# A change to a kernel

A Trainium2 kernel in raw Bass. Each change is traced through the code before it is run; then its result is given, and at the end why.

## The inputs

From the reference program:

~~~python
D_MODEL = 1024
BATCH = 1
SEQ = 512
DEPTH = 2
HEAD_DIM = 64
DIFF_HEADS = 4
DIFF_QK_W = DIFF_HEADS * 2 * HEAD_DIM
DIFF_V_W = DIFF_HEADS * 2 * HEAD_DIM
DIL_HEADS = 8
DIL_W = DIL_HEADS * HEAD_DIM
DIL_PATTERNS = ((128, 1), (512, 4), (2048, 16))
HGRN_HEADS = 4
HGRN_DK = 128
HGRN_DV = 128
HGRN_K_W = HGRN_HEADS * HGRN_DK
HGRN_V_W = HGRN_HEADS * HGRN_DV
HGRN_CHUNK = 64
N_BRANCH = 3
D_FF = 2816
Q_BLOCK = 128
NORM_EPS = 1e-6
N_ALIBI = DIFF_HEADS + DIL_HEADS
ALIBI_A_IDX = (0, 3, 6, 9)
ALIBI_B_IDX = (1, 2, 4, 5, 7, 8, 10, 11)
IN_SIZES = (DIFF_QK_W, DIFF_QK_W, DIFF_V_W, DIL_W, DIL_W, DIL_W,
            HGRN_K_W, HGRN_K_W, HGRN_K_W, HGRN_V_W, HGRN_V_W, N_BRANCH * D_MODEL)
D_IN = sum(IN_SIZES)
kernel_name = "hybrid_diffattn_dilated_hgrn2_gated_encoder"
_drawn_inputs = setup_inputs
def setup_inputs(seed: int = 0) -> dict:
    key = jax.random.key(seed)
    ks = jax.random.split(key, 24)
    f32 = jnp.float32
    dense = lambda k, shape, fan_in: jax.random.normal(k, shape, f32) * fan_in ** -0.5
    gain = lambda k, shape: 1.0 + 0.02 * jax.random.normal(k, shape, f32)
    return {
        "x": jax.random.normal(ks[0], (BATCH, SEQ, D_MODEL), f32),
        "ffn1_norm": gain(ks[1], (DEPTH, D_MODEL)),
        "ffn1_w_gate": dense(ks[2], (DEPTH, D_MODEL, D_FF), D_MODEL),
        "ffn1_w_up": dense(ks[3], (DEPTH, D_MODEL, D_FF), D_MODEL),
        "ffn1_w_down": dense(ks[4], (DEPTH, D_FF, D_MODEL), D_FF),
        "mix_norm": gain(ks[5], (DEPTH, D_MODEL)),
        "w_in": dense(ks[6], (DEPTH, D_MODEL, D_IN), D_MODEL),
        "diff_lambda_q1": 0.1 * jax.random.normal(ks[7], (DEPTH, HEAD_DIM), f32),
        "diff_lambda_k1": 0.1 * jax.random.normal(ks[8], (DEPTH, HEAD_DIM), f32),
        "diff_lambda_q2": 0.1 * jax.random.normal(ks[9], (DEPTH, HEAD_DIM), f32),
        "diff_lambda_k2": 0.1 * jax.random.normal(ks[10], (DEPTH, HEAD_DIM), f32),
        "diff_subln": gain(ks[11], (DEPTH, 2 * HEAD_DIM)),
        "hgrn_lower_bounds": 0.1 * jax.random.normal(ks[12], (DEPTH, HGRN_K_W), f32),
        "hgrn_norm": gain(ks[13], (DEPTH, HGRN_DV)),
        "w_branch_a": dense(ks[14], (DEPTH, DIFF_V_W, D_MODEL), DIFF_V_W),
        "w_branch_b": dense(ks[15], (DEPTH, DIL_W, D_MODEL), DIL_W),
        "w_branch_c": dense(ks[16], (DEPTH, HGRN_V_W, D_MODEL), HGRN_V_W),
        "w_out": dense(ks[17], (DEPTH, D_MODEL, D_MODEL), D_MODEL),
        "ffn2_norm": gain(ks[18], (DEPTH, D_MODEL)),
        "ffn2_w_gate": dense(ks[19], (DEPTH, D_MODEL, D_FF), D_MODEL),
        "ffn2_w_up": dense(ks[20], (DEPTH, D_MODEL, D_FF), D_MODEL),
        "ffn2_w_down": dense(ks[21], (DEPTH, D_FF, D_MODEL), D_FF),
        "final_norm": gain(ks[22], (D_MODEL,)),
    }
def setup_inputs(seed=0):
    import zlib
    import numpy as np
    out = dict(_drawn_inputs(seed))
    spreads = {}
    factors = {'ffn1_norm': 3.486,
     'diff_lambda_q2': 5.358,
     'diff_subln': 17.19,
     'hgrn_norm': 22.664,
     'ffn2_norm': 5.394,
     'final_norm': 7.98,
     'hgrn_lower_bounds': 3.149}
    for name, (base, spread) in spreads.items():
        noise = np.random.default_rng([zlib.crc32(name.encode()), seed]).standard_normal(out[name].shape)
        drawn = base * np.exp(spread * noise) if base else spread * noise
        out[name] = __import__('jax').numpy.asarray(drawn.astype(out[name].dtype))
    for name, factor in factors.items():
        out[name] = (out[name] * factor).astype(out[name].dtype)
    return out
~~~

## The kernel

This version passes the check below. Parts that the changes do not touch are left out, as marked.

~~~python
import concourse.bass as bass
from concourse import mybir
import numpy as np
F32 = mybir.dt.float32
F32R = mybir.dt.float32r
U8 = mybir.dt.uint8
BF16 = mybir.dt.bfloat16
ALU = mybir.AluOpType
ACT = mybir.ActivationFunctionType
AX = mybir.AxisListType
DEPTH, D, SEQ, DFF = 2, 1024, 512, 2816
P = 128
KD = D // P
KF = DFF // P
TT_ = SEQ // P
# ... lines 16 to 20 left out
CS = 64
NC = SEQ // CS
LEVELS = (32, 16, 8, 4, 2, 1)
F_CAP = 43.6
SCALE = 64 ** -0.5
BASE = 1152
UW = 896
# ... lines 28 to 34 stand in the diff
C_P6 = 128
CH = 196
G_FFN1, G_MIX, G_FFN2, G_SUB, G_HG, LB, OMLB, NLAM, NPAR = 0, 8, 16, 24, 25, 26, 30, 34, 36
def build(nc, xT, wgu, wdn, wproj, wmerge, wout, gains, final_g, lb_raw, lam_in, ident_c, masks_c,
# ... lines 39 to 41 left out
    with ctx:
        def at(name, words, offset, dt=F32):
            return nc.alloc_sbuf_tensor_at(name, [P, words], dt, offset=BASE + offset)
        def tiles(t, n=SEQ):
            return t[:, :].rearrange("p (a n) -> p a n", n=n)
        KB = 1024
# ... lines 48 to 52 left out
        HB = 80 * KB
        h = tiles(at("h", KD * SEQ, HB))
        ZB = 96 * KB
        zs = lambda s: ZB + 2 * KB * s
        z = tiles(at("z", 52 * SEQ, ZB))
        CB = zs(52)
        SB = CB + 6 * KB
        mask_f = tiles(at("mask_f", len(LEVELS) * P, zs(40)), P)
        act_hi = tiles(at("act_hi", KF * SEQ, zs(0), F32R))
        act_lo = tiles(at("act_lo", KF * SEQ, zs(22), F32R))
        silu_g = tiles(at("silu_g", 2 * SEQ, zs(44)))
        act_f = tiles(at("act_f", 2 * SEQ, zs(46)))
# ... lines 65 to 85 stand in the diff
        v_st = at("v_st", SEQ, SB + 11 * KB)
        v_tok = at("v_tok", SEQ, SB + 13 * KB)
        nf = tiles(at("nf", 2 * SEQ, HB))
        kk = tiles(at("kk", 2 * SEQ, HB + 4 * KB))
        ln1 = tiles(at("ln1", 2 * SEQ, HB + 8 * KB))
        gg = tiles(at("gg", 2 * SEQ, HB + 12 * KB))
        xy = [nf, ln1]
        run = tiles(at("run", 2 * SEQ, zs(36)))
        qk64 = tiles(at("qk64", 4 * SEQ, zs(38)))
        k_sum = at("k_sum", SEQ, zs(42))
        og_t = at("og_t", SEQ, zs(43))
        qkl = [tiles(at(f"qkl{b}", 2 * SEQ, zs(44 + 2 * b))) for b in range(2)]
        q_far = tiles(at("q_far", 6 * P, zs(48)), P)
        hq = at("hq", SEQ, zs(50))
        hi_st = at("hi_st", SEQ, zs(51))
        AT_ = at("AT", 5 * SEQ, SB)
        AT = tiles(AT_)
        ATd = tiles(AT_, SEQ + P)[:, :, 0:P]
        i_tok = at("i_tok", SEQ, SB + 10 * KB)
# ... lines 105 to 108 left out
        masks = tiles(at("masks", len(LEVELS) * SEQ, CB + 1 * KB, U8))
# ... lines 110 to 116 left out
        tot, ttot = small[:, 80:96], small[:, 96:104]
        fin_g = small[:, 104:112]
        lbr, lbt, lamp = small[:, 112:120], small[:, 120:132], small[:, 132:152]
        bank = [ctx.enter_context(nc.psum_tensor(f"bank{b}", [P, SEQ], F32)) for b in range(8)]
# ... lines 121 to 127 stand in the diff
        raw_in = [ctx.enter_context(nc.semaphore(f"raw_in{s}")) for s in range(4)]
        att = {b: {n: ctx.enter_context(nc.semaphore(f"{n}_{b}")) for n in
# ... lines 130 to 136 stand in the diff
            sp.dma_start(small[:, 104:112], final_g[:, :]).then_inc(X.par_in, 16)
            sp.dma_start(h[:, :, :], xT.rearrange("(k p) n -> p k n", p=P)).then_inc(X.x_in, 16)
            def chunk(l, base, i, c, src, row, words):
                n = l * CH + (base + c) + i * 4
                sp.wait_ge(X.lo_done, n + 1)
                sp.dma_start(raw[:, c, 0:words], src[bass.ds(row, 1), :, :].rearrange("a p n -> (a p) n"))\
# ... lines 143 to 170 left out
            sp.wait_ge(X.out_done, 16 * KD)
        @block.gpsimd
        def _(pool):
            pool.sem_inc(X.lo_done, 4)
            def split(l, base, i, c, words):
                n = l * CH + (base + c) + i * 4
                pool.wait_ge(raw_in[c], loaded(l, base, i, c))
# ... lines 178 to 182 left out
                nc.gpsimd.tensor_tensor(lo, w, hi.bitcast(F32), ALU.subtract).then_inc(X.lo_done, 1)
# ... lines 184 to 206 left out
        def _(pe):
# ... lines 208 to 210 left out
            mm = nc.tensor.matmul
            def block_products(dst, c, blocks, xh, xl, start, stop):
                for b, k in blocks:
                    w1, w2 = w_hi[:, c % 2, b * P:(b + 1) * P], w_lo[:, c % 2, b * P:(b + 1) * P]
                    first, last = start and b == blocks[0][0], stop and b == blocks[-1][0]
# ... lines 216 to 219 left out
            def weights(l, base, i, c, lag):
                n = l * CH + (base + c) + i * 4
                pe.wait_ge(X.lo_done, n + 5)
                if lag:
                    pe.wait_ge(X.prod_taken, n + 5 - lag)
            def phase_start(l, base):
                pe.wait_ge(X.prod_taken, l * CH + base + 4)
                pe.nop(nofuse=True)
            xh, xl = (lambda k: x_hi[:, k, :]), (lambda k: x_lo[:, k, :])
            def product(l, base, i, c, dst, lag=4):
                weights(l, base, i, c, lag)
                block_products(dst, c, [(k, k) for k in range(KD)], xh, xl, True, True)\
                    .then_inc(X.chunk_done, 1)
# ... lines 233 to 249 left out
            def norm(nu):
                pe.wait_ge(X.sq_ready, nu * KD + KD)
                token_sums(lambda k: h_sq[:, k, :], KD, bank[7]).then_inc(X.n_stat, 1)
# ... lines 253 to 275 left out
            def scores(a, u):
                pe.wait_ge(a["out"], u + 1)
                pe.wait_ge(a["stage"], u + 1)
# ... lines 279 to 288 left out
            mm(bank[7][:, 0:4], ones[0:64, :], lamp[0:64, 8:12], start=True, stop=True).then_inc(X.pre_exp, 1)
            with pe.Fori(0, DEPTH) as l:
                norm(l * 3)
                ffn(l, 0)
                norm(l * 3 + 1)
# ... lines 294 to 330 stand in the diff
                            pe.wait_ge(X.od_taken, u * 4 + (a - 1))
                        for b in range(4):
                            if a != b:
                                rhs = q_far[:, far[a, b], :] if (a, b) in far else qk64[:, int(a > b), sl(b)]
# ... lines 335 to 352 stand in the diff
                phase_start(l, C_P3)
                pe.wait_ge(X.hg_out, l * 4 + 4 + 1)
                pe.nop(nofuse=True)
                with pe.Fori(0, 4) as i:
                    u = l * 4 + i
                    scores(A, u)
                    product(l, C_P3, i, 0, bank[0], lag=2)
                    merge(l, C_P3, i, 1, bank[2], bank[3], yc_hi, yc_lo)
                    pe.wait_ge(A["vtok"], u + 1)
                    for t in range(TT_):
                        pe.wait_ge(A["pd"], u * 4 + (t + 1))
                        if t >= 2:
                            pe.wait_ge(A["pt"], u * 4 + (t - 1))
                        transposes(bank[6 + t % 2], S[:, 0, t, :]).then_inc(A["tr"], 1)
                    product(l, C_P3, i, 2, bank[1], lag=2)
                    pe.wait_ge(A["pt"], u * 4 + 4)
# ... lines 369 to 371 left out
                    m.then_inc(A["pv"], 1)
                    merge(l, C_P3, i, 3, bank[2], bank[3], yc_hi, yc_lo)
                    pe.wait_ge(A["osq"], u + 1)
                    token_sums(lambda k: o_sq[:, :], 1, bank[5]).then_inc(A["st"], 1)
                    pe.wait_ge(A["rc"], u + 1)
                    spread(bank[7]).then_inc(A["bc"], 1)
                B = att["b"]
                phase_start(l, C_P4)
                pe.wait_ge(A["out"], l * 4 + 4 + 1)
                pe.nop(nofuse=True)
                with pe.Fori(0, 2) as i:
                    for r in range(2):
                        u = l * 4 + i * 2 + r
                        scores(B, u)
                        merge(l, C_P4, i, 2 * r, bank[0], bank[1], ya_hi, ya_lo)
                        pe.wait_ge(B["vtok"], u + 1)
                        for g in range(8):
                            pe.wait_ge(B["pd"], u * 8 + (g + 1))
                            if g >= 2:
                                pe.wait_ge(B["pt"], u * 8 + (g - 1))
                            transposes(bank[6 + g % 2], S[:, g // 4, g % 4, :]).then_inc(B["tr"], 1)
                        for m_ in range(2):
# ... lines 394 to 400 stand in the diff
                phase_start(l, C_P5)
                pe.wait_ge(B["out"], l * 4 + 4 + 1)
                pe.nop(nofuse=True)
                with pe.Fori(0, 2) as i:
                    for c in range(4):
                        merge(l, C_P5, i, c, bank[2 * (c % 2)], bank[2 * (c % 2) + 1], yb_hi, yb_lo)
                phase_start(l, C_P6)
                pe.wait_ge(X.m_ready, l + 1)
                pe.nop(nofuse=True)
                with pe.Fori(0, 2) as i:
                    for c in range(4):
                        weights(l, C_P6, i, c, 4)
                        block_products(bank[c], c, [(k, k) for k in range(KD)], lambda k: m_hi[:, k, :],
                                       lambda k: m_lo[:, k, :], True, True).then_inc(X.chunk_done, 1)
# ... lines 415 to 418 left out
        def _(act):
            A_ = nc.scalar.activation
# ... lines 421 to 431 left out
            def norm(nu):
                for k in range(KD):
                    act.wait_ge(X.h_upd, nu * KD + (k + 1))
                    A_(h_sq[:, k, :], h[:, k, :], ACT.Square).then_inc(X.sq_ready, 1)
                act.wait_ge(X.n_ms, nu + 1)
                A_(rt, ms, ACT.Sqrt).then_inc(X.n_rt, 1)
            def halves(nx):
                for k in range(KD):
                    act.wait_ge(X.xf_ready, nx * KD + (k + 1))
                    A_(x_hi[:, k, :], x_f[:, k % 2, :], ACT.Copy).then_inc(X.xhi_ready, 1)
            def ffn(l, s):
                with act.Fori(0, KF // 2) as i:
                    for v in range(2):
                        n = l * CH + (GU[s] + 2 * v) + i * 4
                        act.wait_ge(X.chunk_done, n + 3)
                        act.wait_ge(X.prod_taken, n + 2)
                        A_(silu_g[:, v, :], bank[2 * v][:, :], ACT.Silu).then_inc(X.silu_done, 1)
            def take(l, base, i, c, slot):
                n = l * CH + (base + c) + i * 4
                act.wait_ge(X.chunk_done, n + 3)
                act.nop(nofuse=True)
                A_(z[:, bass.ds(slot, 1), :].rearrange("p a n -> p (a n)"), bank[c][:, :], ACT.Copy)\
                    .then_inc(X.prod_taken, 1)
            def gate(l, base, i, c, b, count):
                n = l * CH + (base + c) + i * 4
                act.wait_ge(X.chunk_done, n + 3)
                act.wait_ge(X.gate_done, count + 1)
                A_(gate_t[:, :], bank[b][:, :], ACT.Tanh, scale=0.5).then_inc(X.gate_ready, 1)
            def stage(dst, slot):
                return A_(dst[:, :], z[:, bass.ds(slot, 1), :].rearrange("p a n -> p (a n)"), ACT.Copy)
            def attention_in(a, u, tables, qkv):
                act.wait_ge(a["ttr"], u * 8 + 1)
                for m, row in enumerate(tables):
                    act.dma_start(bias[:, m, :], bias_c[bass.ds(row, 1), :, :].rearrange("a p n -> (a p) n"))\
                        .then_inc(a["tbl"], 16)
                act.wait_ge(a["sc"], u * 8 + 1)
                act.nop(nofuse=True)
                for dst, slot in zip((q_st, k_st, v_st), qkv):
                    stage(dst, slot)
                act.drain().then_inc(a["stage"], 1)
                act.wait_ge(a["vt"], u + 1)
                A_(v_tok[:, :], bank[6][:, :], ACT.Copy).then_inc(a["vtok"], 1)
                for g in range(8):
                    act.wait_ge(a["ttr"], u * 8 + (g + 1) + 1)
                    A_(S[:, g // 4, g % 4, :], S[:, g // 4, g % 4, :], ACT.Exp, bias=neg_max[:, g:g + 1],
                       scale=-1.0, accum_out=p_sum[:, g:g + 1]).then_inc(a["exp"], 1)
            def p_columns(a, u, n, g, dst):
                t = g % 4
                act.wait_ge(a["tr"], u * n + (g + 1))
                A_(dst[:, :, t * P:(t + 1) * P], bank[6 + g % 2][:, :].rearrange("p (k n) -> p k n", n=P),
                   ACT.Copy).then_inc(a["pt"], 1)
            with act.Fori(0, DEPTH) as l:
                norm(l * 3)
                halves(l * 3)
                ffn(l, 0)
                norm(l * 3 + 1)
# ... lines 488 to 503 stand in the diff
                    act.drain()
# ... lines 505 to 554 stand in the diff
                        p_columns(A, u, 4, t, pT_a)
                    act.wait_ge(A["pv"], u + 1)
                    A_(o_sq[:, :], bank[4][:, :], ACT.Square)
                    A_(o_f[:, :], bank[4][:, :], ACT.Copy)
                    act.drain().then_inc(A["osq"], 1)
                    gate(l, C_P3, i, 3, 2, l * 24 + i * 2 + 1)
                    act.wait_ge(A["ms"], u + 1)
                    A_(rt, ms, ACT.Sqrt).then_inc(A["rt"], 1)
                B = att["b"]
                act.wait_ge(A["out"], l * 4 + 4 + 1)
                act.wait_ge(X.prod_taken, l * CH + (C_P4 + 4))
                act.nop(nofuse=True)
                with act.Fori(0, 2) as i:
                    for r in range(2):
# ... lines 569 to 578 stand in the diff
                act.dma_start(h[:, :, :], h_save.rearrange("(k p) n -> p k n", p=P)).then_inc(X.h_back, 16)
                with act.Fori(0, 2) as i:
                    for c in range(4):
                        gate(l, C_P5, i, c, 2 * (c % 2), l * 24 + i * 4 + (16 + c))
# ... lines 583 to 587 left out
        def _(dve):
            V = nc.vector
            dve.sem_inc(X.prod_taken, 4)
            dve.sem_inc(X.lev_taken, 2)
# ... lines 592 to 632 left out
            dve.sem_inc(X.h_upd, KD)
# ... lines 634 to 638 left out
            def inverse_rms(width, stat, done_ms, rt_in, done_rc, nu, ready):
                dve.wait_ge(ready, nu + 1)
                V.tensor_scalar(ms, stat[:, 0:4], 1.0 / width, EPS, ALU.mult, ALU.add).then_inc(done_ms, 1)
                dve.wait_ge(rt_in, nu + 1)
                V.reciprocal(rs, rt).then_inc(done_rc, 1)
            def norm(nu, g0):
                inverse_rms(D, bank[7], X.n_ms, X.n_rt, X.n_rc, nu, X.n_stat)
                dve.wait_ge(X.n_bc, nu + 1)
                for k in range(KD + 1):
                    if k < KD:
                        V.scalar_tensor_tensor(x_f[:, k % 2, :], h[:, k, :], par[:, g0 + k:g0 + k + 1],
                                               bank[6][:, :], ALU.mult, ALU.mult).then_inc(X.xf_ready, 1)
                    if k >= 1:
                        dve.wait_ge(X.xhi_ready, nu * KD + k)
# ... lines 653 to 655 left out
            def ffn(l, s):
                with dve.Fori(0, KF // 2) as i:
                    for v in range(2):
# ... lines 659 to 663 left out
                        dve.drain().then_inc(X.prod_taken, 2)
# ... lines 665 to 670 left out
                with dve.Fori(0, KD // 2) as i:
                    for v in range(2):
# ... lines 673 to 677 left out
                        dve.drain().then_inc(X.prod_taken, 2)
            def take(l, base, i, c, b, slot):
                n = l * CH + (base + c) + i * 4
                dve.wait_ge(X.chunk_done, n + 3)
                dve.nop(nofuse=True)
                V.tensor_copy(z[:, bass.ds(slot, 1), :].rearrange("p a n -> p (a n)"), bank[b][:, :])\
                    .then_inc(X.prod_taken, 1)
            def gated_sum(l, base, i, c, b, count, j, how):
                dve.wait_ge(X.gate_ready, count + 1)
                dve.wait_ge(X.chunk_done, l * CH + (base + c + 3) + i * 4)
# ... lines 688 to 690 left out
                dve.drain().then_inc(X.prod_taken, 1)
# ... lines 692 to 703 left out
            def row_max(a, u, tables):
                dve.wait_ge(a["tbl"], (u + 1) * (16 * tables))
                for g in range(8):
# ... lines 707 to 709 left out
                    V.tensor_tensor_reduce(out=S[:, m, t, :], in0=bank[4 + g % 2][:, :],
                                           in1=bias[:, m if tables == 2 else 0, 384 - t * P:384 - t * P + SEQ],
                                           scale=-SCALE, scalar=3.0e38, op0=ALU.add, op1=ALU.min,
# ... lines 713 to 717 left out
            def split(hi, lo, src):
                V.tensor_copy(hi, src)
                dve.drain()
                V.tensor_tensor(lo, src, hi.bitcast(F32), ALU.subtract)
            tile_of = lambda t, j: t[:, bass.ds(j, 1), :].rearrange("p a n -> p (a n)")
            with dve.Fori(0, DEPTH) as l:
                V.tensor_copy(par, par2[:, bass.ds(l * NPAR, NPAR)])
                dve.drain()
# ... lines 726 to 737 stand in the diff
                    V.tensor_scalar(nf[:, :, :], f2, -1.0, F_CAP, ALU.mult, ALU.min)
                    dve.drain().then_inc(X.hg_nf, 1)
                    dve.wait_ge(X.hg_ln, u + 1)
                    V.tensor_tensor(nf[:, :, :], nf[:, :, :], ln1[:, :, :], ALU.subtract)
                    V.tensor_tensor(gg[:, :, :], gg[:, :, :], ln1[:, :, :], ALU.subtract)
                    dve.drain().then_inc(X.hg_ar, 1)
# ... lines 744 to 750 stand in the diff
                                    rc(run[:, 1, :]), ALU.subtract)
                    dve.drain().then_inc(X.hg_rem, 1)
                    dve.wait_ge(X.hg_kexp, u + 1)
# ... lines 754 to 793 stand in the diff
                    dve.drain()
                    V.tensor_tensor(qk64[:, 0:2, :], qk64[:, 0:2, :],
                                    hq[:, :].rearrange("p (a n) -> p a n", a=1).broadcast_to([P, 2, SEQ]), ALU.mult)
                    V.tensor_tensor(qk64[:, 2:4, :], qk64[:, 2:4, :], kk[:, :, :], ALU.mult)
# ... lines 798 to 803 stand in the diff
                    dve.wait_ge(X.lev_mm, u * 8 + 2)
                    b5 = bank[5][:, :].rearrange("p (a n) -> p a n", n=P)
                    V.tensor_copy(ATd[0:CS, :, CS:P], b5[0:CS, :, CS:P])
                    V.tensor_copy(ATd[CS:P, :, 0:CS], b5[CS:P, :, 0:CS])
                    dve.drain().then_inc(X.lev_taken, 1)
                    r4 = lambda t: t.rearrange("p (a s n) -> p a s n", s=2, n=CS)
                    for row, outer, d in ((0, 1, 0), (2, 0, 0), (1, 0, 1), (3, 1, 1)):
                        t_in = tot[:, 8 * d:8 * d + 8].rearrange("p (a s) -> p a s", s=2)[:, :, 1 - outer:2 - outer]
# ... lines 812 to 818 stand in the diff
                    V.tensor_scalar(q_far[:, 3, :], qk64[:, 1, sl(1)], sc(1, 2), None, ALU.mult)
                    V.tensor_scalar(q_far[:, 4, :], qk64[:, 1, sl(0)], sc(1, 1), None, ALU.mult)
                    dve.drain()
                    V.tensor_scalar(q_far[:, 2, :], q_far[:, 1, :], sc(0, 1), None, ALU.mult)
# ... lines 823 to 837 stand in the diff
                    dve.drain()
                    V.tensor_tensor(ho_f[:, :], ho_f[:, :], og_t[:, :], ALU.mult)
# ... lines 840 to 845 stand in the diff
                    row_max(A, u, 1)
                    V.tensor_scalar(p_c2, p_rs[:, 4:8], par[:, NLAM:NLAM + 1], None, ALU.mult)
                    for t in range(TT_):
                        V.tensor_scalar(S[:, 0, t, :], S[:, 0, t, :], p_rs[:, t:t + 1], None, ALU.mult)
                    dve.drain()
                    for t in range(TT_):
                        V.scalar_tensor_tensor(S[:, 0, t, :], S[:, 1, t, :], p_c2[:, t:t + 1], S[:, 0, t, :],
                                               ALU.mult, ALU.add).then_inc(A["pd"], 1)
# ... lines 854 to 858 left out
                    dve.wait_ge(A["bc"], u + 1)
# ... lines 860 to 863 left out
                    dve.drain().then_inc(A["out"], 1)
                B = att["b"]
                with dve.Fori(0, 2) as i:
                    for r in range(2):
                        u = l * 4 + i * 2 + r
                        row_max(B, u, 2)
                        for g in range(8):
                            V.tensor_scalar(S[:, g // 4, g % 4, :], S[:, g // 4, g % 4, :], p_rs[:, g:g + 1],
                                            None, ALU.mult).then_inc(B["pd"], 1)
                        gated_sum(l, C_P4, i, 2 * r, 1, l * 24 + i * 4 + (8 + 2 * r), i * 4 + 2 * r, "more")
                        dve.wait_ge(B["pv"], u + 1)
                        split(tile_of(yb_hi, i * 2 + r), tile_of(yb_lo, i * 2 + r), bank[4][:, :])
                        dve.drain().then_inc(B["out"], 1)
# ... lines 877 to 883 left out
                with dve.Fori(0, 2) as i:
                    for c in range(4):
                        dve.wait_ge(X.chunk_done, l * CH + (C_P6 + c + 3) + i * 4)
                        hj = tile_of(h, i * 4 + c)
                        V.tensor_tensor(hj, bank[c][:, :], hj, ALU.add).then_inc(X.h_upd, 1)
                        dve.drain().then_inc(X.prod_taken, 1)
# ... lines 890 to 894 left out
            for k in range(KD):
                V.scalar_tensor_tensor(h_sq[:, k, :], h[:, k, :], fin_g[:, k:k + 1], bank[6][:, :],
                                       ALU.mult, ALU.mult).then_inc(X.out_ready, 1)
# ... lines 898 to 915 left out
def kernel(**inputs):
# ... lines 917 to 921 left out
        b = w.reshape(k // P, P, n // P, P).transpose(2, 1, 0, 3)
        return b[cols]
    def chunks(w, cols):
# ... lines 925 to 933 stand in the diff
        for f in ("ffn1", "ffn2"):
            g = chunks(a[f + "_w_gate"][l], slice(None))
            u = chunks(a[f + "_w_up"][l], slice(None))
            gu.append(np.stack([g, u], axis=1).reshape(-1, P, D))
            d = blocks(a[f + "_w_down"][l], slice(None)).reshape(KD, P, 2, HALF * P).transpose(0, 2, 1, 3)
            dn.append(d.reshape(-1, P, HALF * P))
        proj.append(chunks(a["w_in"][l], order))
# ... lines 941 to 964 left out
~~~

## The check

Each version is built for the chip and then run in the instruction-level simulator with its race detector on. The run must end, and the outputs must be finite and agree with the reference within bounds. A version can fail by a data race, a semaphore race, a deadlock, NaN or inf, wrong values, a read of memory that it has not written, or a refusal by the build. The simulator fills memory that was never written with NaN and refuses most reads of bytes that still belong to an earlier tile.

## Change 1, to the kernel above

~~~diff
--- before.py
+++ after.py
@@ -28,7 +28,7 @@
 GU = (0, 136)
 DN = (44, 180)
 C_P1 = 60
-C_P2 = 80
+C_P2 = 64
 C_P3 = 96
 C_P4 = 112
 C_P5 = 120
@@ -65,21 +65,21 @@
         x_f = tiles(at("x_f", 2 * SEQ, zs(48)))
         h_sq = tiles(at("h_sq", KD * SEQ, SB))
         ya_hi = tiles(at("ya_hi", 4 * SEQ, zs(0), F32R))
-        ya_lo = tiles(at("ya_lo", 4 * SEQ, zs(4), F32R))
-        yc_hi = tiles(at("yc_hi", 4 * SEQ, zs(8), F32R))
-        yc_lo = tiles(at("yc_lo", 4 * SEQ, zs(12), F32R))
-        yb_hi = tiles(at("yb_hi", 4 * SEQ, zs(20), F32R))
-        yb_lo = tiles(at("yb_lo", 4 * SEQ, zs(24), F32R))
+        ya_lo = tiles(at("ya_lo", 4 * SEQ, zs(5), F32R))
+        yc_hi = tiles(at("yc_hi", 4 * SEQ, zs(10), F32R))
+        yc_lo = tiles(at("yc_lo", 4 * SEQ, zs(15), F32R))
+        yb_hi = tiles(at("yb_hi", 4 * SEQ, zs(24), F32R))
+        yb_lo = tiles(at("yb_lo", 4 * SEQ, zs(28), F32R))
         merged = tiles(at("merged", KD * SEQ, zs(44)))
-        m_hi = tiles(at("m_hi", KD * SEQ, zs(28), F32R))
-        m_lo = tiles(at("m_lo", KD * SEQ, zs(36), F32R))
-        o_f = at("o_f", SEQ, zs(16))
-        o_sq = at("o_sq", SEQ, zs(17))
-        gate_t = at("gate_t", SEQ, zs(18))
-        gated = at("gated", SEQ, zs(19))
+        m_hi = tiles(at("m_hi", KD * SEQ, zs(32), F32R))
+        m_lo = tiles(at("m_lo", KD * SEQ, zs(0), F32R))
+        o_f = at("o_f", SEQ, zs(20))
+        o_sq = at("o_sq", SEQ, zs(21))
+        gate_t = at("gate_t", SEQ, zs(22))
+        gated = at("gated", SEQ, zs(23))
         S = at("S", 8 * SEQ, HB)[:, :].rearrange("p (m t n) -> p m t n", m=2, n=SEQ)
         pT_a = tiles(at("pT_a", 4 * SEQ, HB + 8 * KB))
-        pT_b = at("pT_b", 8 * SEQ, zs(8))[:, :].rearrange("p (m t n) -> p m t n", m=2, n=SEQ)
+        pT_b = [tiles(at(f"pT_b{m}", 4 * SEQ, zs(10 + 5 * m))) for m in range(2)]
         bias = tiles(at("bias", 2 * UW, SB), UW)
         q_st = at("q_st", SEQ, SB + 7 * KB)
         k_st = at("k_st", SEQ, SB + 9 * KB)
@@ -121,7 +121,7 @@
         names = """x_in par_in const_in lo_done chunk_done prod_taken silu_done act_ready h_upd
             sq_ready n_stat n_ms n_rt n_rc n_bc xf_ready xhi_ready xn_ready h_saved h_back out_done
             pre_lam pre_exp par_ready gate_done
-            hg_stage hg_it hg_itok hg_nf hg_ln hg_ar hg_kexp hg_rem hg_e hg_ks hg_q64 hg_q128
+            hg_stage hg_it hg_itok hg_nf hg_ln hg_ar hg_kexp hg_rem hg_e hg_q64 hg_q128
             hg_og lv_sub lv_exp lv_mul lev_mm lev_taken od_mm od_taken hg_pv hg_sq hg_st hg_ms
             hg_rt hg_rc hg_bc hg_out out_ready gate_ready m_ready""".split()
         sem = {n: ctx.enter_context(nc.semaphore(n)) for n in names}
@@ -130,7 +130,7 @@
                    "tbl stage vt vtok sc ttr exp pd tr pt pv osq st ms rt rc bc out".split()} for b in "ab"}
         X = type("Sems", (), sem)
         def loaded(l, base, i, c):
-            return ((l * (CH // 4) + i) + (base // 4 + 1)) * 16
+            return ((l * (CH // 4) + i) + ((base + c) // 4 + 1)) * 16
         block = ctx.enter_context(nc.Block())
         @block.sync
         def _(sp):
@@ -294,37 +294,32 @@
                 phase_start(l, C_P1)
                 pe.wait_ge(X.xn_ready, l * 24 + 16)
                 pe.nop(nofuse=True)
-                with pe.Fori(0, 5) as i:
-                    for c in range(4):
-                        product(l, C_P1, i, c, bank[c])
-                phase_start(l, C_P2)
+                for c in range(4):
+                    product(l, C_P1, 0, c, bank[c])
+                sl = lambda t: slice(t * P, (t + 1) * P)
+                def level(u, n, lhs, rhs):
+                    pe.wait_ge(X.lev_taken, u * 8 + (n + 1))
+                    b = bank[4 + n % 2]
+                    for t in range(TT_):
+                        m = mm(b[:, sl(t)], lhs[:, sl(t)], rhs[:, sl(t)], start=True, stop=True)
+                    m.then_inc(X.lev_mm, 1)
                 with pe.Fori(0, 4) as i:
                     u = l * 4 + i
-                    product(l, C_P2, i, 0, bank[0])
+                    product(l, C_P2, i * 2, 0, bank[0])
                     pe.wait_ge(X.hg_stage, u + 1)
                     transposes(bank[6], hi_st).then_inc(X.hg_it, 1)
-                    product(l, C_P2, i, 1, bank[1])
-                    product(l, C_P2, i, 2, bank[2])
-                    pe.wait_ge(X.hg_out, u + 1)
-                    def level(n, lhs, rhs):
-                        pe.wait_ge(X.lev_taken, u * 8 + (n + 1))
-                        b = bank[4 + n % 2]
-                        for t in range(TT_):
-                            r = slice(t * P, (t + 1) * P)
-                            m = mm(b[:, r], lhs[:, r], rhs[:, r], start=True, stop=True)
-                        m.then_inc(X.lev_mm, 1)
-                    pe.wait_ge(X.hg_ks, u + 1)
-                    level(0, k_sum, hq)
                     pe.wait_ge(X.hg_q64, u + 1)
+                    level(u, 0, k_sum, hq)
                     pe.wait_ge(X.lev_taken, u * 8 + 2)
                     for t in range(TT_):
                         a, b = slice(t * P, t * P + CS), slice(t * P + CS, (t + 1) * P)
                         mm(bank[5][0:CS, b], qk64[:, 2, a], qk64[:, 0, b], start=True, stop=True)
                         m = mm(bank[5][CS:P, a], qk64[:, 3, b], qk64[:, 1, a], start=True, stop=True)
                     m.then_inc(X.lev_mm, 1)
+                    product(l, C_P2, i * 2, 1, bank[1])
                     pe.wait_ge(X.hg_q128, u + 1)
                     pe.wait_ge(X.hg_itok, u + 1)
-                    sl = lambda t: slice(t * P, (t + 1) * P)
+                    pe.wait_ge(X.hg_out, u + 1)
                     far = {(0, 2): 0, (1, 3): 1, (0, 3): 2, (3, 1): 3, (2, 0): 4, (3, 0): 5}
                     for a in range(4):
                         if a >= 2:
@@ -335,18 +330,22 @@
                                 m = mm(bank[6 + a % 2][:, sl(b)], qk64[:, 2 + int(a > b), sl(a)], rhs,
                                        start=True, stop=True)
                         m.then_inc(X.od_mm, 1)
+                        if a == 1:
+                            product(l, C_P2, i * 2, 2, bank[2])
                     for j in range(len(LEVELS)):
-                        if j == 2:
-                            product(l, C_P2, i, 3, bank[3])
                         pe.wait_ge(X.lv_mul, u * 6 + (j + 1) + 1)
-                        level(j + 2, qkl[j % 2][:, 1, :], qkl[j % 2][:, 0, :])
+                        level(u, j + 2, qkl[j % 2][:, 1, :], qkl[j % 2][:, 0, :])
+                        if j in (1, 2, 3):
+                            product(l, C_P2, i * 2, j + 2, bank[(j + 2) % 4])
                     pe.wait_ge(X.od_taken, u * 4 + 4)
                     pe.wait_ge(X.lev_taken, u * 8 + 10)
                     for a in range(4):
                         m = mm(bank[6][:, :], i_tok[:, sl(a)], AT[:, a, :], start=(a == 0), stop=(a == 3))
                     m.then_inc(X.hg_pv, 1)
+                    product(l, C_P2, i * 2, 6, bank[2])
                     pe.wait_ge(X.hg_sq, u + 1)
                     token_sums(lambda k: ho_sq[:, :], 1, bank[7]).then_inc(X.hg_st, 1)
+                    product(l, C_P2, i * 2, 7, bank[3])
                     pe.wait_ge(X.hg_rc, u + 1)
                     spread(bank[7]).then_inc(X.hg_bc, 1)
                 A = att["a"]
@@ -394,7 +393,7 @@
                             pe.wait_ge(B["pt"], u * 8 + 4 * (m_ + 1))
                             for k in range(TT_):
                                 m = mm(bank[4][64 * m_:64 * m_ + 64, :],
-                                       v_tok[:, k * P + 64 * m_:k * P + 64 * m_ + 64], pT_b[:, m_, k, :],
+                                       v_tok[:, k * P + 64 * m_:k * P + 64 * m_ + 64], pT_b[m_][:, k, :],
                                        start=(k == 0), stop=(k == TT_ - 1))
                         m.then_inc(B["pv"], 1)
                         merge(l, C_P4, i, 2 * r + 1, bank[2], bank[3], ya_hi, ya_lo)
@@ -488,16 +487,17 @@
                 halves(l * 3 + 1)
                 act.wait_ge(X.xn_ready, l * 24 + 16)
                 act.dma_start(h_save.rearrange("(k p) n -> p k n", p=P), h[:, :, :]).then_inc(X.h_saved, 16)
-                with act.Fori(0, 5) as i:
-                    for c in range(4):
-                        take(l, C_P1, i, c, i * 4 + c)
-                with act.Fori(0, 4) as i:
-                    u = l * 4 + i
-                    act.wait_ge(X.prod_taken, l * CH + (C_P2 + 4))
+                for c in range(4):
+                    take(l, C_P1, 0, c, 5 * c)
+                def lv(u, j):
+                    act.wait_ge(X.lv_sub, u * 6 + (j + 1))
+                    A_(xy[j % 2][:, :, :], xy[j % 2][:, :, :], ACT.Exp).then_inc(X.lv_exp, 1)
+                def head_start(i, u, taken):
+                    act.wait_ge(X.prod_taken, taken)
                     act.wait_ge(X.lv_mul, u * 6 + 1)
                     act.nop(nofuse=True)
-                    stage(hq, i + 8)
-                    stage(hi_st, i + 12)
+                    stage(hq, i + 10)
+                    stage(hi_st, i + 15)
                     act.drain().then_inc(X.hg_stage, 1)
                     act.wait_ge(X.hg_nf, u + 1)
                     A_(kk[:, :, :], nf[:, :, :], ACT.Exp)
@@ -505,50 +505,64 @@
                     A_(ln1[:, :, :], kk[:, :, :], ACT.Ln, bias=1.0)
                     A_(gg[:, :, :], kk[:, :, :], ACT.Ln, bias=1.0, scale=lb_h[:, 0:1])
                     act.drain().then_inc(X.hg_ln, 1)
-                    act.wait_ge(X.hg_it, u + 1)
-                    A_(i_tok[:, :], bank[6][:, :], ACT.Copy).then_inc(X.hg_itok, 1)
+                def head_exps(u):
                     act.wait_ge(X.hg_ar, u + 1)
                     A_(kk[:, :, :], nf[:, :, :], ACT.Exp).then_inc(X.hg_kexp, 1)
-                    take(l, C_P2, i, 0, i + 20)
                     act.wait_ge(X.hg_rem, u + 1)
                     A_(qk64[:, 0:2, :], run[:, :, :], ACT.Exp)
                     A_(qk64[:, 2:4, :], qk64[:, 2:4, :], ACT.Exp)
                     act.drain().then_inc(X.hg_e, 1)
-                    take(l, C_P2, i, 1, i + 24)
-                    take(l, C_P2, i, 2, i + 28)
-                    act.wait_ge(X.hg_out, u + 1)
-                    act.nop(nofuse=True)
-                    A_(og_t[:, :], z[:, bass.ds(i + 16, 1), :].rearrange("p a n -> p (a n)"), ACT.Tanh, scale=0.5)\
-                        .then_inc(X.hg_og, 1)
-                    def lv(j):
-                        act.wait_ge(X.lv_sub, u * 6 + (j + 1))
-                        A_(xy[j % 2][:, :, :], xy[j % 2][:, :, :], ACT.Exp).then_inc(X.lv_exp, 1)
-                    lv(0)
-                    lv(1)
+                    lv(u, 0)
+                    lv(u, 1)
+                def head(i, last):
+                    u = l * 4 + i
+                    act.wait_ge(X.hg_it, u + 1)
+                    A_(i_tok[:, :], bank[6][:, :], ACT.Copy).then_inc(X.hg_itok, 1)
+                    take(l, C_P2, i * 2, 0, i + 20)
+                    take(l, C_P2, i * 2, 1, i + 1)
                     for a in range(4):
+                        if a == 2:
+                            take(l, C_P2, i * 2, 2, i + 6)
                         act.wait_ge(X.od_mm, u * 4 + (a + 1))
                         for lo_, hi_ in ((0, a), (a + 1, 4)):
                             if hi_ > lo_:
                                 A_(AT[:, a, lo_ * P:hi_ * P], bank[6 + a % 2][:, lo_ * P:hi_ * P], ACT.Copy)
                         act.drain().then_inc(X.od_taken, 1)
-                    lv(2)
-                    lv(3)
-                    take(l, C_P2, i, 3, i + 32)
-                    lv(4)
-                    lv(5)
+                    lv(u, 2)
+                    lv(u, 3)
+                    take(l, C_P2, i * 2, 3, i + 11)
+                    lv(u, 4)
+                    take(l, C_P2, i * 2, 4, i + 16)
+                    lv(u, 5)
+                    act.wait_ge(X.hg_out, u + 1)
+                    act.nop(nofuse=True)
+                    A_(og_t[:, :], z[:, bass.ds(i + 20, 1), :].rearrange("p a n -> p (a n)"), ACT.Tanh, scale=0.5)\
+                        .then_inc(X.hg_og, 1)
+                    take(l, C_P2, i * 2, 5, i + 24)
+                    if not last:
+                        head_start(i + 1, u + 1, l * CH + (C_P2 + 5 + 4) + i * 8)
                     act.wait_ge(X.hg_pv, u + 1)
                     A_(ho_sq[:, :], bank[6][:, :], ACT.Square)
                     A_(ho_f[:, :], bank[6][:, :], ACT.Copy)
                     act.drain().then_inc(X.hg_sq, 1)
+                    take(l, C_P2, i * 2, 6, i + 28)
                     act.wait_ge(X.hg_ms, u + 1)
                     A_(rt, ms, ACT.Sqrt).then_inc(X.hg_rt, 1)
+                    if not last:
+                        head_exps(u + 1)
+                    take(l, C_P2, i * 2, 7, i + 32)
+                head_start(0, l * 4, l * CH + (C_P1 + 4 + 4))
+                head_exps(l * 4)
+                with act.Fori(0, 3) as i:
+                    head(i, False)
+                head(3, True)
                 A = att["a"]
                 act.wait_ge(X.hg_out, l * 4 + 4 + 1)
                 act.wait_ge(X.prod_taken, l * CH + (C_P3 + 4))
                 act.nop(nofuse=True)
                 with act.Fori(0, 4) as i:
                     u = l * 4 + i
-                    attention_in(A, u, [i], (i + 20, i + 24, i + 28))
+                    attention_in(A, u, [i], (i + 24, i + 28, i + 32))
                     gate(l, C_P3, i, 1, 2, l * 24 + i * 2)
                     act.wait_ge(A["pd"], u * 4 + 4)
                     for t in range(TT_):
@@ -569,10 +583,10 @@
                         u = l * 4 + i * 2 + r
                         p = i * 2 + r
                         attention_in(B, u, [i * 4 + (4 + 2 * r), i * 4 + (5 + 2 * r)],
-                                     (p + 32, p + 36, p + 40))
+                                     (p * 5 + 4, p + 36, p + 40))
                         gate(l, C_P4, i, 2 * r, 0, l * 24 + i * 4 + (8 + 2 * r))
                         for g in range(8):
-                            p_columns(B, u, 8, g, pT_b[:, g // 4, :, :])
+                            p_columns(B, u, 8, g, pT_b[g // 4])
                         gate(l, C_P4, i, 2 * r + 1, 2, l * 24 + i * 4 + (9 + 2 * r))
                 act.wait_ge(B["out"], l * 4 + 4 + 1)
                 act.wait_ge(X.h_saved, l * 16 + 16)
@@ -726,12 +740,44 @@
                 norm(l * 3, G_FFN1)
                 ffn(l, 0)
                 norm(l * 3 + 1, G_MIX)
-                dve.wait_ge(X.prod_taken, l * CH + (C_P2 + 4))
                 dve.wait_ge(X.h_saved, l * 16 + 16)
                 dve.nop(nofuse=True)
-                with dve.Fori(0, 4) as i:
-                    u = l * 4 + i
-                    f2 = z[:, 0:8, :].rearrange("p (d a) n -> p d a n", d=2)[:, :, bass.ds(i, 1), :]\
+                rc = lambda t: t.rearrange("p (c t) -> p c t", t=CS)
+                sl = lambda t: slice(t * P, (t + 1) * P)
+                def halves_of(t, m):
+                    return t.rearrange("p (b s m) -> p b s m", s=2, m=m)
+                def level_sub(j):
+                    m = LEVELS[j]
+                    nb = SEQ // (2 * m)
+                    x, y = halves_of(xy[j % 2][:, 0, :], m), halves_of(xy[j % 2][:, 1, :], m)
+                    rf, rb = halves_of(run[:, 0, :], m), halves_of(run[:, 1, :], m)
+                    cf = rf[:, :, 0, m - 1:m].broadcast_to([P, nb, m])
+                    cb = rb[:, :, 1, 0:1].broadcast_to([P, nb, m])
+                    V.tensor_tensor(x[:, :, 1, :], rf[:, :, 1, :], cf, ALU.subtract)
+                    V.tensor_tensor(y[:, :, 0, :], cf, rf[:, :, 0, :], ALU.subtract)
+                    V.tensor_tensor(x[:, :, 0, :], rb[:, :, 0, :], cb, ALU.subtract)
+                    V.tensor_tensor(y[:, :, 1, :], cb, rb[:, :, 1, :], ALU.subtract)
+                    dve.drain().then_inc(X.lv_sub, 1)
+                def level_mul(u, j):
+                    m = LEVELS[j]
+                    dve.wait_ge(X.lv_exp, u * 6 + (j + 1))
+                    dve.wait_ge(X.lev_mm, u * 8 + (j + 1))
+                    e, o = xy[j % 2], qkl[j % 2]
+                    V.tensor_tensor(o[:, 0, :], e[:, 0, :], hq[:, :], ALU.mult)
+                    for s in range(2):
+                        V.tensor_tensor(halves_of(o[:, 1, :], m)[:, :, s, :], halves_of(e[:, 1, :], m)[:, :, s, :],
+                                        halves_of(kk[:, s, :], m)[:, :, s, :], ALU.mult)
+                    dve.drain().then_inc(X.lv_mul, 1)
+                def level_take(u, j):
+                    dve.wait_ge(X.lev_mm, u * 8 + (j + 3))
+                    dve.nop(nofuse=True)
+                    V.copy_predicated(ATd, masks[:, j, :].rearrange("p (a n) -> p a n", n=P),
+                                      bank[4 + j % 2][:, :].rearrange("p (a n) -> p a n", n=P))
+                    dve.drain().then_inc(X.lev_taken, 1)
+                def head_gates(i, u, taken):
+                    dve.wait_ge(X.prod_taken, taken)
+                    dve.nop(nofuse=True)
+                    f2 = z[:, 0:10, :].rearrange("p (d a) n -> p d a n", d=2)[:, :, bass.ds(i, 1), :]\
                         .rearrange("p d a n -> p d (a n)")
                     V.tensor_copy(lb_h[:, 0:1], par[:, bass.ds(i + LB, 1)])
                     V.tensor_copy(lb_h[:, 1:2], par[:, bass.ds(i + OMLB, 1)])
@@ -744,7 +790,6 @@
                     V.tensor_tensor_scan(run[:, 0, :], run_mask[:, :], gg[:, 0, :], 0.0, ALU.mult, ALU.add)
                     V.tensor_tensor_scan(run[:, 1, ::-1], run_mask[:, :], gg[:, 1, ::-1], 0.0, ALU.mult, ALU.add)
                     dve.drain()
-                    rc = lambda t: t.rearrange("p (c t) -> p c t", t=CS)
                     V.tensor_tensor(rc(qk64[:, 2, :]), rc(run[:, 0, :])[:, :, CS - 1:CS].broadcast_to([P, NC, CS]),
                                     rc(run[:, 0, :]), ALU.subtract)
                     V.tensor_tensor(rc(qk64[:, 3, :]), rc(run[:, 1, :])[:, :, 0:1].broadcast_to([P, NC, CS]),
@@ -754,40 +799,10 @@
                     V.tensor_scalar(kk[:, :, :], kk[:, :, :], lb_h[:, 1:2], None, ALU.mult)
                     dve.drain()
                     V.tensor_tensor(k_sum[:, :], kk[:, 0, :], kk[:, 1, :], ALU.add)
-                    dve.drain().then_inc(X.hg_ks, 1)
-                    def halves_of(t, m):
-                        return t.rearrange("p (b s m) -> p b s m", s=2, m=m)
-                    def level_sub(j):
-                        m = LEVELS[j]
-                        nb = SEQ // (2 * m)
-                        x, y = halves_of(xy[j % 2][:, 0, :], m), halves_of(xy[j % 2][:, 1, :], m)
-                        rf, rb = halves_of(run[:, 0, :], m), halves_of(run[:, 1, :], m)
-                        cf = rf[:, :, 0, m - 1:m].broadcast_to([P, nb, m])
-                        cb = rb[:, :, 1, 0:1].broadcast_to([P, nb, m])
-                        V.tensor_tensor(x[:, :, 1, :], rf[:, :, 1, :], cf, ALU.subtract)
-                        V.tensor_tensor(y[:, :, 0, :], cf, rf[:, :, 0, :], ALU.subtract)
-                        V.tensor_tensor(x[:, :, 0, :], rb[:, :, 0, :], cb, ALU.subtract)
-                        V.tensor_tensor(y[:, :, 1, :], cb, rb[:, :, 1, :], ALU.subtract)
-                        dve.drain().then_inc(X.lv_sub, 1)
-                    def level_mul(j):
-                        m = LEVELS[j]
-                        dve.wait_ge(X.lv_exp, u * 6 + (j + 1))
-                        dve.wait_ge(X.lev_mm, u * 8 + (j + 2 if j >= 2 else 1 + j))
-                        e, o = xy[j % 2], qkl[j % 2]
-                        dve.wait_ge(X.hg_stage, u + 1)
-                        V.tensor_tensor(o[:, 0, :], e[:, 0, :], hq[:, :], ALU.mult)
-                        for s in range(2):
-                            V.tensor_tensor(halves_of(o[:, 1, :], m)[:, :, s, :], halves_of(e[:, 1, :], m)[:, :, s, :],
-                                            halves_of(kk[:, s, :], m)[:, :, s, :], ALU.mult)
-                        dve.drain().then_inc(X.lv_mul, 1)
-                    def level_take(j):
-                        dve.wait_ge(X.lev_mm, u * 8 + (j + 3))
-                        dve.nop(nofuse=True)
-                        V.copy_predicated(ATd, masks[:, j, :].rearrange("p (a n) -> p a n", n=P),
-                                          bank[4 + j % 2][:, :].rearrange("p (a n) -> p a n", n=P))
-                        dve.drain().then_inc(X.lev_taken, 1)
+                def head_decays(u):
                     level_sub(0)
                     level_sub(1)
+                    dve.wait_ge(X.hg_stage, u + 1)
                     dve.wait_ge(X.hg_e, u + 1)
                     V.tensor_copy(tot[:, 0:8], rc(qk64[:, 0, :])[:, :, CS - 1])
                     V.tensor_copy(tot[:, 8:16], rc(qk64[:, 1, :])[:, :, 0])
@@ -798,6 +813,8 @@
                     tv = tot.rearrange("p (a s) -> p a s", s=2)
                     V.tensor_tensor(ttot, tv[:, :, 0], tv[:, :, 1], ALU.mult)
                     dve.drain().then_inc(X.hg_q64, 1)
+                def head(i, last):
+                    u = l * 4 + i
                     dve.wait_ge(X.lev_mm, u * 8 + 1)
                     V.tensor_copy(ATd, bank[4][:, :].rearrange("p (a n) -> p a n", n=P))
                     dve.drain().then_inc(X.lev_taken, 1)
@@ -812,7 +829,6 @@
                         v = r4(qk64[:, row, :])[:, :, outer, :]
                         V.tensor_tensor(v, v, t_in.broadcast_to([P, TT_, CS]), ALU.mult)
                     dve.drain()
-                    sl = lambda t: slice(t * P, (t + 1) * P)
                     sc = lambda d, t: ttot[:, 4 * d + t:4 * d + t + 1]
                     V.tensor_scalar(q_far[:, 0, :], qk64[:, 0, sl(2)], sc(0, 1), None, ALU.mult)
                     V.tensor_scalar(q_far[:, 1, :], qk64[:, 0, sl(3)], sc(0, 2), None, ALU.mult)
@@ -823,15 +839,19 @@
                     V.tensor_scalar(q_far[:, 5, :], q_far[:, 4, :], sc(1, 2), None, ALU.mult)
                     dve.drain().then_inc(X.hg_q128, 1)
                     for j in range(len(LEVELS)):
-                        level_mul(j)
+                        level_mul(u, j)
                         if j + 2 < len(LEVELS):
                             level_sub(j + 2)
                         if j >= 1:
-                            level_take(j - 1)
-                    level_take(len(LEVELS) - 1)
+                            level_take(u, j - 1)
+                    level_take(u, len(LEVELS) - 1)
+                    if not last:
+                        head_gates(i + 1, u + 1, l * CH + (C_P2 + 3 + 4) + i * 8)
                     dve.wait_ge(X.hg_og, u + 1)
-                    V.scalar_tensor_tensor(og_t[:, :], og_t[:, :], 1.0, tile_of(z, i + 16), ALU.add, ALU.mult)
+                    V.scalar_tensor_tensor(og_t[:, :], og_t[:, :], 1.0, tile_of(z, i + 20), ALU.add, ALU.mult)
                     inverse_rms(P, bank[7], X.hg_ms, X.hg_rt, X.hg_rc, u, X.hg_st)
+                    if not last:
+                        head_decays(u + 1)
                     dve.wait_ge(X.hg_bc, u + 1)
                     V.scalar_tensor_tensor(ho_f[:, :], ho_f[:, :], par[:, G_HG:G_HG + 1], bank[7][:, :],
                                            ALU.mult, ALU.mult)
@@ -840,6 +860,11 @@
                     dve.drain()
                     split(tile_of(yc_hi, i), tile_of(yc_lo, i), ho_f[:, :])
                     dve.drain().then_inc(X.hg_out, 1)
+                head_gates(0, l * 4, l * CH + (C_P1 + 2 + 4))
+                head_decays(l * 4)
+                with dve.Fori(0, 3) as i:
+                    head(i, False)
+                head(3, True)
                 A = att["a"]
                 with dve.Fori(0, 4) as i:
                     u = l * 4 + i
@@ -925,9 +950,9 @@
         b = blocks(w, cols)
         return b.reshape(b.shape[0], P, -1)
     gu, dn, proj, mrg, wo = [], [], [], [], []
-    order = list(range(28, 32)) + list(range(32, 36)) + list(range(24, 28)) + list(range(36, 40)) + list(range(40, 44))
+    order = [28, 32, 24, 36]
     for i in range(4):
-        order += [i, 4 + i, 8 + i, 12 + i]
+        order += [40 + i] + ([29 + i, 33 + i, 25 + i, 37 + i] if i < 3 else [12, 13, 14, 15]) + [i, 4 + i, 8 + i]
     for i in range(4):
         order += [16 + i, 20 + i]
     for l in range(DEPTH):
~~~

### Trace

1. Hunks in order.
- `C_P2 = 64`; P1 is 4 products (60..63), P2 is 32 (64..95).
- Slots for `ya`, `yc`, `yb`, `m_hi`, `m_lo`, `o_f`..`gated` move; `pT_b` becomes two tiles.
- `hg_ks` is removed; `loaded` uses `(base + c) // 4`.
- PE: four P1 products; eight products per head, `c` from 0 to 7, destinations `bank[0..3]`; `level` takes `u`.
- ACT: `head_start`, `head_exps`, `head`; takes with `c` from 0 to 7; attention slots move.
- DVE: `head_gates`, `head_decays`, `head`; `hg_ks` goes and `hg_stage` moves.
- Host `order` follows the new product order.

2. Do slots and host order agree? P1 order `[28, 32, 24, 36]` goes to `5 * c`: slots 0, 5, 10, 15. Head i loads 40+i to slot i+20, then f, f, hq and hi of head i+1 to i+1, i+6, i+11, i+16, then q, k, v to i+24, i+28, i+32. For i=3 the four are 12..15, in slots 4, 9, 14, 19, which branch b reads as `p * 5 + 4`. `f2` with a=5 reads slots i and 5+i. These agree.

3. Do moved tiles cover live slots? `yc_hi` (10..13) and `yc_lo` (15..18) take slot 10+i and 15+i only after head i has staged them, and slots 14 and 19 stay free for branch b. `ya` uses 0..3 and 5..8, sparing 4 and 9. `pT_b` lies over `yc` in P4, behind `act.wait_ge(X.prod_taken, l * CH + (C_P4 + 4))`. `m_lo` at 0..7 covers `ya`, whose P4 merges finish before `phase_start(l, C_P5)` passes. The lines that write `m_hi` and `m_lo` are left out. No overlap appears in the printed lines.

4. Do the counts agree? 60+4=64 and 64+4*8=96=`C_P3`. A product with lag 4 waits `prod_taken >= n + 1`; with the initial 4 this means product n-4 has been taken. Takes are issued by ACT in order c=0..7. The wait of `head_gates(0)`, `C_P1 + 2 + 4`, covers two takes, which are both f chunks; the later one, `C_P2 + 3 + 4 + i * 8`, covers c=0..2. Both suffice.

5. Which bank does each take read? PE: `product(l, C_P2, i * 2, j + 2, bank[(j + 2) % 4])` for j=1,2,3 gives c=3 in bank 3, c=4 in bank 0, c=5 in bank 1; then c=6 goes to `bank[2]` and c=7 to `bank[3]`. ACT's `take` is not in the diff and reads `bank[c][:, :]`. So `take(l, C_P2, i * 2, 4, i + 16)` reads bank 4, and c=5, 6, 7 read banks 5, 6, 7. Those hold level, P·V and statistics results. The values in slots i+16, i+24, i+28, i+32 would be wrong on every schedule.

6. Is the read of bank 4 ordered with its other users? For u=0: ACT issues `lv(u, 4)`, then take 4, then `lv(u, 5)`. Take 4 waits `chunk_done` for product 4, so PE's level index 4 (j=2, bank 4) is behind it. PE next writes bank 4 in level index 6 (j=4). Its waits are `lv_mul >= 6` and `lev_taken >= 7`. The sixth `lv_mul`, counting the initial one, comes from `level_mul(u, 4)`, which waits for `lv_exp >= 5`, incremented by `lv(u, 4)`, issued before take 4. `lev_taken` comes from DVE. Product 5, issued in between, waits for no take later than product 1's. Nothing holds PE's write until ACT's take 4 has read bank 4.

7. DVE's `level_take(u, 2)` also reads `bank[4 + j % 2]`, bank 4, with nothing ordering it against take 4. The Trainium skill's PSUM page says two engines on one bank and quadrant at once raise a collision, reads against reads included. Take 5 has the same relation with level 7 in bank 5: `lv(u, 5)` is released before it.

8. Does the software pipeline also close a circle? On DVE, `head` for i=0 calls `head_gates(i + 1, u + 1, ...)` before `inverse_rms`. `head_gates` still contains the unchanged `dve.wait_ge(X.hg_kexp, u + 1)`: between hunks the line offset stays 45, so no new function starts there. With its u=1 it needs `hg_kexp >= 2`. ACT gives the second increment in `head_exps(u + 1)`, which follows `act.wait_ge(X.hg_ms, u + 1)`. `hg_ms` is incremented by `inverse_rms`, which DVE reaches only after `head_gates`. Could an initial increment free it? Such lines are left out, but an initial `hg_kexp` would void the guard before DVE rewrites `kk`. So head 0 hangs after `hg_sq` and take 6.

9. Remaining places. The `hg_ks` wait ordered `k_sum` before level 0; now `hg_q64`, incremented after DVE's drain following `k_sum`, covers it, and the `hg_stage` wait in `head_decays` covers `hq`. `level_mul`'s `lev_mm >= u * 8 + (j + 1)` for j=2 is 3, which is level index 2, the last reader of `qkl[0]`; this closes. PE's `hg_itok` wait precedes the od products' writes to bank 6. `hg_out` moved to before the od products, and ACT waits for it again before `og_t`.

10. Two failures lie in the first head of layer 0. The unordered accesses to banks 4 and 5 come at takes 4 and 5, during the levels. The circular wait on `hg_kexp` and `hg_ms` comes afterwards, once the levels and P·V are done. With the race detector on, the bank 4 race is forecast to be reported first; a hang is the second candidate. Wrong values would only be compared at the end.

Verdict before the run: it fails with a data race (chance of passing: 2 in 100).

### Result

The version failed with a data race.

~~~text
PsumBankConflict: PSUM bank conflict (core 0): Activation READ(bank4) and the earlier DVE READ(bank4) both use PSUM bank 4, partitions 0-31, and nothing orders them: the earlier instruction is DVE instruction #203 and engine Activation is only synchronized with DVE instructions through #194.
Prior Instruction I-5276 : DVE CopyPredicated out=[dt.float32@AT_98_set:[[2560, 128], [640, 4], [1, 128]]] in=[dt.uint8@masks_104_set+1024:[[3072, 128], [1, 512]], dt.float32@bank4_set:[[512, 128], [1, 512]]] 
Current Instruction I-4049 : ACT Activation out=[dt.float32@z_55_set:R[Activation_tmp_4047][[26624, 128], [1, 512]]] in=[dt.float32@bank4_set:[[512, 128], [1, 512]], 0, 1, 0] func=ActivationFunctionType.Copy  update:S[prod_taken]++1
~~~

## Trying a fix

Steps 5 and 7: Activation's I-4049 is take 4 reading bank4; I-5276, DVE #203, is `level_take`, beyond Activation's synchronization through #194. `take` must read `bank[c % 4]`, where PE writes. Step 8's hidden circle needs the `hg_kexp` wait after `inverse_rms`, in `head_decays`.

~~~diff
--- before.py
+++ after.py
@@ -450,5 +450,5 @@
                 act.wait_ge(X.chunk_done, n + 3)
                 act.nop(nofuse=True)
-                A_(z[:, bass.ds(slot, 1), :].rearrange("p a n -> p (a n)"), bank[c][:, :], ACT.Copy)\
+                A_(z[:, bass.ds(slot, 1), :].rearrange("p a n -> p (a n)"), bank[c % 4][:, :], ACT.Copy)\
                     .then_inc(X.prod_taken, 1)
             def gate(l, base, i, c, b, count):
@@ -796,9 +796,9 @@
                                     rc(run[:, 1, :]), ALU.subtract)
                     dve.drain().then_inc(X.hg_rem, 1)
+                def head_decays(u):
                     dve.wait_ge(X.hg_kexp, u + 1)
                     V.tensor_scalar(kk[:, :, :], kk[:, :, :], lb_h[:, 1:2], None, ALU.mult)
                     dve.drain()
                     V.tensor_tensor(k_sum[:, :], kk[:, 0, :], kk[:, 1, :], ALU.add)
-                def head_decays(u):
                     level_sub(0)
                     level_sub(1)
~~~

All eight takes now read the bank that PE wrote, and lag 4 protects each reuse. DVE reaches `hg_ms` before it waits for the next head's `hg_kexp`; scaling `kk` and forming `k_sum` still precede `level_sub(0)` and `hg_q64`. The remaining risk is lifetime: `ho_f` now lives across the next head's start, and its placement is left out. The printed counts close, so a pass is likely. Chance of passing: 84 in 100.

The patched version passed the check.

The run confirms the patched version in the simulator; it was not run on a chip. `bank[c % 4]` cures the fault. The move of `wait_ge(X.hg_kexp, u + 1)` was not tested alone; it defers the `kk` scaling and `k_sum` until after `inverse_rms`. "needs the `hg_kexp` wait after `inverse_rms`" is too strong: ACT could instead issue that `Exp` before its `hg_ms` wait.

## Why change 1 failed

A PSUM read has to name the bank that its product was written to. The Trainium skill's PSUM page adds that ACT and DVE reads overlapping on one bank and quadrant raise an error and return wrong data. Before the change `take` was called with c from 0 to 3 only, so bank and index agreed. The code alone also gives wrong slot values on a chip (not run).

The trace in hindsight. The forecast was right. Step 5 decided it by setting `bank[(j + 2) % 4]` against `bank[c][:, :]`; step 7 named the very pair reported, `level_take(u, 2)` against take 4.

Step 8's circle was not run by itself, because the race came first. The printed order supports it; only initial counts are left out there. The patched version lacks that circle, since DVE now passes `inverse_rms` before it waits for the next head's `hg_kexp`; its pass does not prove that the circle would have hung. Step 3 rested partly on left-out lines for `m_hi` and `m_lo`.

To carry over. When a change widens the range of an index that a helper also uses as a PSUM bank number, match each producer's destination bank with the bank the helper reads, for the new values as well as the old.
